# Rescheduling of the last block's Winograd operand sums, casts and convolution steps, plus the branch-B layer-norm jobs of the other blocks

A Trainium2 kernel in raw Bass, reviewed for correctness before it was run.

## The reference

~~~python
import jax, jax.numpy as jnp
from jax import lax
import numpy as np
D_MODEL = 1024
BATCH = 1
SEQ = 2048
DEPTH = 1
DEC_BATCH = 1
DEC_SEQ = 64
PAST_LEN = 1024
CHUNK = 64
N_BRANCH = 4
W_BR = D_MODEL // 2
GMLP_CHUNK = 128
GMLP_HEADS = 4
GMLP_HD = W_BR // GMLP_HEADS
CONV_K = 31
POOL_WINDOWS = (2, 4, 8, 16)
POOL_GROUPS = len(POOL_WINDOWS)
POOL_GD = W_BR // POOL_GROUPS
POOL_STATE = max(POOL_WINDOWS) - 1
SHORT_K = 3
N_PARTS = 12
N_IN = N_PARTS * W_BR + N_BRANCH * D_MODEL
SPLITS = tuple(W_BR * i for i in range(1, N_PARTS + 1))
EPS = 1e-6
kernel_name = 'hybrid_gated_branch_streaming_step'
def rmsnorm(x, g):
    xf = x.astype(jnp.float32)
    r = lax.rsqrt(jnp.mean(xf * xf, axis=-1, keepdims=True) + EPS)
    return (xf * r).astype(x.dtype) * g
def layernorm(x, g, b):
    xf = x.astype(jnp.float32)
    mu = jnp.mean(xf, axis=-1, keepdims=True)
    var = jnp.mean(jnp.square(xf - mu), axis=-1, keepdims=True)
    return ((xf - mu) * lax.rsqrt(var + EPS)).astype(x.dtype) * g + b
def causal_depthwise(ext, w):
    c = ext.shape[-1]
    return lax.conv_general_dilated(ext, w[:, None, :].astype(ext.dtype), window_strides=(1,),
                                    padding='VALID', dimension_numbers=('NWC', 'WIO', 'NWC'),
                                    feature_group_count=c)
def gmlp_spatial(u, v, w_s, b_s):
    bsz, t, _ = v.shape
    ln = min(t, GMLP_CHUNK)
    n = t // ln
    mask = jnp.tril(jnp.ones((ln, ln), v.dtype))
    w = w_s[:, :ln, :ln] * mask
    vc = v.reshape(bsz, n, ln, GMLP_HEADS, GMLP_HD)
    mixed = jnp.einsum('hts,bnshc->bnthc', w, vc) + b_s[:, :ln].T[None, None, :, :, None]
    return u * mixed.reshape(bsz, t, W_BR)
def multiscale_pool(ext, start_pos, pool_w, pool_scale):
    bsz = ext.shape[0]
    t = ext.shape[1] - POOL_STATE
    xf = ext.astype(jnp.float32)
    cs = jnp.concatenate([jnp.zeros_like(xf[:, :1]), jnp.cumsum(xf, axis=1)], axis=1)
    pos = start_pos + jnp.arange(t)
    x_tok = xf[:, POOL_STATE:]
    outs = []
    for g, w in enumerate(POOL_WINDOWS):
        sl = slice(g * POOL_GD, (g + 1) * POOL_GD)
        hi = cs[:, POOL_STATE + 1:, sl]
        lo = cs[:, POOL_STATE + 1 - w:POOL_STATE + 1 - w + t, sl]
        cnt = jnp.minimum(pos + 1, w).astype(jnp.float32)[None, :, None]
        outs.append((hi - lo) / cnt - x_tok[:, :, sl])
    p = jnp.stack(outs, axis=2).astype(ext.dtype)
    p = jnp.einsum('btgc,gcd->btgd', p, pool_w).reshape(bsz, t, W_BR)
    return p * pool_scale
def trunk(x, conv_states, pool_states, short_states, start_pos, g_pre, g_post, w_in, b_gate,
          ln_v_g, ln_v_b, w_s, b_s, conv_b_w, conv_b_bias, ln_b_g, ln_b_b, pool_w, pool_scale,
          conv_d_w, w_branch, w_out):
    bsz, t, _ = x.shape
    new_conv, new_pool, new_short, v_rows = [], [], [], []
    for l in range(DEPTH):
        h = rmsnorm(x, g_pre[l])
        proj = h @ w_in[l]
        (a_u, a_v, a_z, b_a, b_b, b_z, c_x, c_z, d_b, d_c, d_x, d_z,
         gate_logits) = jnp.split(proj, SPLITS, axis=-1)
        v_n = layernorm(a_v, ln_v_g[l], ln_v_b[l])
        out_a = gmlp_spatial(a_u, v_n, w_s[l], b_s[l]) * jax.nn.silu(a_z)
        glu = b_a * jax.nn.sigmoid(b_b)
        ext_b = jnp.concatenate([conv_states[l], glu], axis=1)
        cb = causal_depthwise(ext_b, conv_b_w[l]) + conv_b_bias[l]
        out_b = jax.nn.silu(layernorm(cb, ln_b_g[l], ln_b_b[l])) * jax.nn.silu(b_z)
        ext_c = jnp.concatenate([pool_states[l], c_x], axis=1)
        out_c = multiscale_pool(ext_c, start_pos, pool_w[l], pool_scale[l]) * jax.nn.silu(c_z)
        ext_d = jnp.concatenate([short_states[l], d_c * d_x], axis=1)
        out_d = d_b * causal_depthwise(ext_d, conv_d_w[l]) * jax.nn.silu(d_z)
        gates = jax.nn.sigmoid(gate_logits + b_gate[l]).reshape(bsz, t, N_BRANCH, D_MODEL)
        merged = gates[:, :, 0] * (out_a @ w_branch[l, 0])
        merged = merged + gates[:, :, 1] * (out_b @ w_branch[l, 1])
        merged = merged + gates[:, :, 2] * (out_c @ w_branch[l, 2])
        merged = merged + gates[:, :, 3] * (out_d @ w_branch[l, 3])
        y = merged @ w_out[l]
        x = x + rmsnorm(y, g_post[l])
        new_conv.append(ext_b[:, -(CONV_K - 1):])
        new_pool.append(ext_c[:, -POOL_STATE:])
        new_short.append(ext_d[:, -(SHORT_K - 1):])
        v_rows.append(v_n)
    return x, jnp.stack(new_conv), jnp.stack(new_pool), jnp.stack(new_short), jnp.stack(v_rows)
def setup_inputs(seed: int = 0) -> dict:
    key = jax.random.key(seed)
    ks = jax.random.split(key, 22)
    n = jax.random.normal
    f32 = jnp.float32
    return {
        'x_prompt': n(ks[0], (BATCH, SEQ, D_MODEL), f32),
        'x_sample': n(ks[1], (DEC_BATCH, DEC_SEQ, D_MODEL), f32),
        'state_conformer_conv': 0.5 * n(ks[2], (DEPTH, DEC_BATCH, CONV_K - 1, W_BR), f32),
        'state_pool': n(ks[3], (DEPTH, DEC_BATCH, POOL_STATE, W_BR), f32),
        'state_short_conv': 0.5 * n(ks[4], (DEPTH, DEC_BATCH, SHORT_K - 1, W_BR), f32),
        'g_pre': 1.0 + 0.05 * n(ks[5], (DEPTH, D_MODEL), f32),
        'g_post': 1.0 + 0.05 * n(ks[6], (DEPTH, D_MODEL), f32),
        'w_in': n(ks[7], (DEPTH, D_MODEL, N_IN), f32) * D_MODEL ** -0.5,
        'b_gate': 0.02 * n(ks[8], (DEPTH, N_BRANCH * D_MODEL), f32),
        'ln_v_g': 1.0 + 0.05 * n(ks[9], (DEPTH, W_BR), f32),
        'ln_v_b': 0.02 * n(ks[10], (DEPTH, W_BR), f32),
        'w_s': n(ks[11], (DEPTH, GMLP_HEADS, GMLP_CHUNK, GMLP_CHUNK), f32) * GMLP_CHUNK ** -0.5,
        'b_s': 1.0 + 0.1 * n(ks[12], (DEPTH, GMLP_HEADS, GMLP_CHUNK), f32),
        'conv_b_w': n(ks[13], (DEPTH, CONV_K, W_BR), f32) * CONV_K ** -0.5,
        'conv_b_bias': 0.02 * n(ks[14], (DEPTH, W_BR), f32),
        'ln_b_g': 1.0 + 0.05 * n(ks[15], (DEPTH, W_BR), f32),
        'ln_b_b': 0.02 * n(ks[16], (DEPTH, W_BR), f32),
        'pool_w': n(ks[17], (DEPTH, POOL_GROUPS, POOL_GD, POOL_GD), f32) * POOL_GD ** -0.5,
        'pool_scale': 1.0 + 0.1 * n(ks[18], (DEPTH, W_BR), f32),
        'conv_d_w': n(ks[19], (DEPTH, SHORT_K, W_BR), f32) * SHORT_K ** -0.5,
        'w_branch': n(ks[20], (DEPTH, N_BRANCH, W_BR, D_MODEL), f32) * W_BR ** -0.5,
        'w_out': n(ks[21], (DEPTH, D_MODEL, D_MODEL), f32) * D_MODEL ** -0.5,
    }
def reference(x_prompt, x_sample, state_conformer_conv, state_pool, state_short_conv, g_pre, g_post,
              w_in, b_gate, ln_v_g, ln_v_b, w_s, b_s, conv_b_w, conv_b_bias, ln_b_g, ln_b_b,
              pool_w, pool_scale, conv_d_w, w_branch, w_out):
    assert x_sample.shape[1] <= CHUNK
    weights = (g_pre, g_post, w_in, b_gate, ln_v_g, ln_v_b, w_s, b_s, conv_b_w, conv_b_bias,
               ln_b_g, ln_b_b, pool_w, pool_scale, conv_d_w, w_branch, w_out)
    bp = x_prompt.shape[0]
    dt = x_prompt.dtype
    zc = jnp.zeros((DEPTH, bp, CONV_K - 1, W_BR), dt)
    zp = jnp.zeros((DEPTH, bp, POOL_STATE, W_BR), dt)
    zs = jnp.zeros((DEPTH, bp, SHORT_K - 1, W_BR), dt)
    y_prompt, conv_p, pool_p, short_p, _ = trunk(x_prompt, zc, zp, zs, 0, *weights)
    y_sample, conv_s, pool_s, short_s, v_s = trunk(x_sample, state_conformer_conv, state_pool,
                                                   state_short_conv, PAST_LEN, *weights)
    return (y_prompt, y_sample, conv_p, pool_p, short_p, conv_s, pool_s, short_s, v_s)
_drawn_inputs = setup_inputs
def setup_inputs(seed=0):
    import zlib
    import numpy as np
    out = dict(_drawn_inputs(seed))
    spreads = {}
    factors = {'state_short_conv': 8.768,
     'b_gate': 8.0,
     'ln_v_b': 2.725,
     'conv_b_bias': 6.788,
     'ln_b_g': 3.954,
     'ln_b_b': 23.286,
     'state_pool': 3.302,
     'pool_scale': 3.015,
     'b_s': 3.374}
    for name, (base, spread) in spreads.items():
        noise = np.random.default_rng([zlib.crc32(name.encode()), seed]).standard_normal(out[name].shape)
        drawn = base * np.exp(spread * noise) if base else spread * noise
        out[name] = __import__('jax').numpy.asarray(drawn.astype(out[name].dtype))
    for name, factor in factors.items():
        out[name] = (out[name] * factor).astype(out[name].dtype)
    return out
~~~

## The kernel before

This version passed the check below.

Parts that the change does not touch are left out, as marked.

~~~python
import concourse.bass as bass
from concourse import mybir
F32 = mybir.dt.float32
F32R = mybir.dt.float32r
ALU = mybir.AluOpType
ACT = mybir.ActivationFunctionType
P = 128
DM = 1024
WB = 512
SEQ = 2048
DEC = 64
KT = DM // P
CT = WB // P
CK = 31
CH = CK - 1
PH = 15
SH = 2
EPS = 1e-6
BLK = 512
NBLK = SEQ // BLK
WMAX = BLK + DEC
RING = 4
AHEAD = RING - 1
SECTIONS = [("B", 8), ("V", 4), ("C", 8), ("M", 8), ("G0", 16), ("D", 16), ("G1", 16),
            ("G2", 12), ("Z", 4), ("G2b", 4), ("G3", 16), ("O", 8)]
GATED = {"G0": (0, 0), "G1": (1, 0), "G2": (2, 0), "G2b": (2, 6), "G3": (3, 0)}
# ... lines 27 to 32 left out
UPB, MAIN = _u, _m
NU = UPB * NBLK
SEVEN = [("G0", 3), ("D", 8), ("G1", 4), ("G2", 4), ("Z", 2), ("G3", 4)]
PAIRS = [(n, q) for n, c in SEVEN for q in range(c)]
PAIR_TILE = [MAIN0["G2b"] if (n, q) == ("G2", 3) else MAIN0[n] + 2 * (q + (n == "G0")) for n, q in PAIRS]
PAIR_CHUNK = [0]
for _n, _q in PAIRS:
    PAIR_CHUNK.append(PAIR_CHUNK[-1] + (9 if _n[0] == "G" else 7))
NPAIR = len(PAIRS)
NCHUNK = PAIR_CHUNK[-1]
SEVEN_AT = UNIT0["G0"] + 4
SEVEN_UNITS = UNIT0["O"] - SEVEN_AT
SEVEN_SIGS = 42
CHUNKS = 8
TOK = 2
N1 = WMAX - TOK * P
TURN = (NCHUNK - 1) % CHUNKS // 2 + 1
SUM_AT = [0, 2, 4, 6, 8, 10, 12, 14, 16, 18, 20, 24, 26]
A_U, A_V, A_Z, B_A, B_B, B_Z, C_X, C_Z, D_B, D_C, D_X, D_Z = range(12)
BRANCHES = [2, 0, 3, 1]
OUTBUF = [0, 1, 0, 1]
COLS = {}
# ... lines 55 to 60 left out
NCOLS = _o
# ... lines 62 to 82 left out
SIDE = side_jobs()
def build(nc, x_t, w_main, w_branch, cols, rows, bs_rows, ws_t, mask_t, pool_w, ident_in,
          st_conv, st_pool, st_short, x_tok_in, y_t, y_tok, conv_p, pool_p, short_p, conv_s, pool_s,
          short_s, v_s):
    at = [0]
    def sb(name, shape, dt=F32, addr=None):
        n = 4
        for s in shape[1:]:
# ... lines 91 to 113 left out
    s_parts = nc.dram_tensor("s_parts", (NPAIR, P, 2, 4 * WB), F32).ap()
    split_main = nc.dram_tensor("split_main", (MAIN, P, 2, DM), F32).ap()
    split_branch = nc.dram_tensor("split_branch", (4 * KT, P, 2, WB), F32).ap()
    GL = CH + BLK + CH + DEC
# ... lines 118 to 122 left out
    EL = PH + BLK + PH + DEC + 2
# ... lines 124 to 155 left out
    mean_mat = sb("mean_mat", [P, P])
    col = sb("col", [P, NCOLS])
    halo_g, halo_c, halo_d = (sb(f"halo_{n}", [P, CT, w]) for n, w in (("g", CH), ("c", PH), ("d", SH)))
    smp_g, smp_c, smp_d = (sb(f"smp_{n}", [P, CT, w]) for n, w in (("g", CH), ("c", PH), ("d", SH)))
    stats = sb("stats", [P, 8, 6])
    mv = sb("mv", [P, 8, 2])
    msq = sb("msq", [P, 8])
    rstd = sb("rstd", [P, 8])
    rstd_hi = sb("rstd_hi", [P, 8], F32R)
    rstd_lo = sb("rstd_lo", [P, 8])
    nhalf = sb("nhalf", [P, 8])
    part = CT * WMAX // 2 * 4
    t_at = [raw_at, raw_at + part, raw_at + 2 * part] + [xr_at + n * part for n in range(4)] + [bs_at]
    t_hi, t_lo, t_sum = {}, {}, {}
    for n, t in enumerate((1, 2, 3, 4)):
        t_hi[t] = sb(f"t_hi{t}", [P, CT, WMAX // 2], F32R, addr=t_at[2 * n])
        t_lo[t] = sb(f"t_lo{t}", [P, CT, WMAX // 2], F32R, addr=t_at[2 * n + 1])
        t_sum[t] = sb(f"t_sum{t}", [P, CT, WMAX // 2], addr=t_at[2 * n + 1])
    assert at[0] <= nc.sbuf_usable_end, (at[0], nc.sbuf_usable_end)
    acc = nc.alloc_psum_tensor("acc", [P, 2, 2, 512], F32).ap()
    side = nc.alloc_psum_tensor("side", [P, 2, 1024], F32).ap()
    sem = nc.alloc_semaphore
    w_landed = [sem(f"w_landed{s}") for s in range(RING)]
    w_hi_done, w_lo_done = sem("w_hi_done"), sem("w_lo_done")
    first_loaded = sem("first_loaded")
# ... lines 181 to 236 left out
    def side_pieces(j):
        return [(0, BLK), (BLK, DEC)] if j == NBLK - 1 else [(0, BLK)]
    def c1(name, i=0):
        return col[:, bass.ds(COLS[name] + i, 1)]
    def f(ap):
        return ap.bitcast(F32)
    TPB = BLK // P
    EARLY = 6
# ... lines 245 to 250 left out
    HALF = WMAX // 2
# ... lines 252 to 264 left out
    def s_pair(j, it):
# ... lines 266 to 270 left out
        return None, None
    def unrolled(eng, j, start, end, body):
        if j:
            for i in range(start, end):
# ... lines 275 to 277 left out
    END_TILES = [(0, P), (P, P), (2 * P, N1 - 2 * P)]
# ... lines 279 to 281 left out
    Y_GROUPS = [(0, CT), (CT, KT)]
    def v_tile(t):
        return side[:, t // 2, t % 2 * 512:t % 2 * 512 + WB]
    def load_x(eng, j):
        for b in range(KT // 2):
            eng.dma_start(xr[:, 2 * b:2 * b + 2, 0:width(j)],
                          x_t[:, 2 * b:2 * b + 2, j * BLK:j * BLK + width(j)]).then_inc(x_loaded[b], 16)
    def each(eng, start, end, body):
        if end - start == 1:
            body(start)
# ... lines 292 to 532 left out
    def _(act):
# ... lines 534 to 597 left out
        def sigmoid_and_copy(j, u, r, q, par, bias=0.0):
            sigmoid(j, u, r, q, par, z_sig_ready, bias)
            act.activation(tv(zc[par], j), accv(r % 2, j), ACT.Copy).then_inc(acc_free[r % 2], 1)
        def load_xres(j):
            act.dma_start(xr[:, :, 0:width(j)], x_t[:, :, j * BLK:j * BLK + width(j)]).then_inc(xres_loaded, 16)
# ... lines 603 to 616 left out
        for k in range(KT):
            act.wait_ge(x_loaded[k // 2], 16)
            act.activation(xg_hi(k), xr[:, k, 0:BLK], ACT.Copy, scale=c1("g_pre", k)).then_inc(xg_hi_done, 1)
        hi(1, 1, DM)
        for k in range(KT):
# ... lines 622 to 629 left out
        for j in range(NBLK):
# ... lines 631 to 634 left out
            for r in range(8):
                u = u0 + r
                tick(j, u, r, u)
                if j == 0 and r < EARLY:
                    done(u)
                    act.activation(raw(u), acc[:, r % 2, 0, :], ACT.Copy).then_inc(acc_free[r % 2], 1)
                    for k in {2: (0, 1), 3: (2, 3, 4, 5), 4: (6, 7)}.get(r, ()):
                        h_part(0, k)
# ... lines 643 to 658 left out
            for r in range(4):
# ... lines 660 to 662 left out
                if last and r == 3:
                    act.activation(v_smp[0:DEC, :], acc[0:DEC, 1, 0, :], ACT.Copy).then_inc(acc_free[1], 1)
                else:
                    act.drain().then_inc(acc_free[r % 2], 1)
            u0 = ub + UNIT0["C"]
            for r in range(8):
# ... lines 669 to 671 left out
                if r % 4 < 2:
# ... lines 673 to 676 left out
                    for n, (t0, m, c0, b, a0) in enumerate(pcs):
                        ins = act.activation(ext[c % 2][:, c0:c0 + m], acc[:, r % 2, b, a0:a0 + m], ACT.Copy)
                    ins.then_inc(acc_free[r % 2], 1)
                else:
                    sigmoid_and_copy(j, u, r, q0 + 4 + c, c % 2)
                s_cast(j, (UNIT0["C"] + r) // 4, r % 4)
            u0 = ub + UNIT0["M"]
            for r in range(8):
# ... lines 685 to 687 left out
                if r % 2 == 0:
                    done(u)
                    if j * 8 + c >= 2:
                        act.wait_ge(cpy_used, j * 8 + c - 1)
                    act.activation(tv(cpy[c % 2], j), accv(0, j), ACT.Copy).then_inc(acc_free[0], 1)
                else:
                    sigmoid_and_copy(j, u, r, q0 + 8 + c, c % 2)
# ... lines 695 to 698 left out
            def gates(name, qg):
                u0, n = ub + UNIT0[name], dict(SECTIONS)[name] // 4
                ph, m0 = GATED[name]
                def body(i, like=0):
                    for r in range(4):
                        tick(j, u0 + i * 4 + r, r, u0 + like * 4 + r)
                        if r % 2 == 0:
                            m = i * 2 + r // 2
                            sigmoid(j, u0 + i * 4 + r, r, q0 + qg + m, (r // 2) % 2, acc_free[0],
                                    c1("b_gate", BRANCHES[ph] * KT + m0 + m))
                            if j:
                                s_cast(j, UNIT0[name] // 4 + i, r)
                if last:
                    act.wait_ge(v_stored, 16)
                    t_cast(1)
                    body(0)
                    for t in (2, 3, 4):
                        t_cast(t)
                    return
                if n > 1:
                    unrolled(act, j, 0, n - 1, body)
                body(n - 1, n - 1)
            gates("G0", 12)
            u0 = ub + UNIT0["D"]
            def body_d(i, par, like):
                for r in range(4):
                    u = u0 + i * 4 + r
                    tick(j, u, r, u0 + like * 4 + r)
                    if r == 0:
                        done(u)
                        act.wait_ge(cpy_used, i + (j * 8 + 4 - 1))
                        act.activation(tv(cpy[par], j), accv(0, j), ACT.Copy).then_inc(acc_free[0], 1)
                    if r == 0:
                        s_cast(j, UNIT0["D"] // 4 + i, r)
                    if r == 3:
                        sigmoid_and_copy(j, u, r, q0 + 20 + i, par)
            if last:
                act.wait_ge(sig_used, q0 + 14)
                seven_pairs()
            else:
                for i in range(4):
                    body_d(i, i % 2, i)
                act.wait_ge(cpy_used, j * 8 + 8)
                load_x(act, j + 1)
                gates("G1", 24)
                gates("G2", 32)
            u0 = ub + UNIT0["Z"]
            for r in range(0 if last else 4):
                tick(j, u0 + r, r, u0 + r)
                act.wait_ge(ln_ready, j * CT + r + 1)
                act.wait_ge(sig_used, q0 + 38 + 2 * r - 1)
                act.activation(sig[0][:, 0:width(j)], cb[:, r, 0:width(j)], ACT.Sigmoid,
                               bias=c1("ln_b", r), scale=c1("ln_g", r)).then_inc(lnsig_ready, 1)
                done(u0 + r)
                act.wait_ge(sig_used, q0 + 38 + 2 * r)
                act.activation(tv(sig[1], j), accv(r % 2, j), ACT.Sigmoid).then_inc(z_sig_ready, 1)
                act.activation(tv(zc[1], j), accv(r % 2, j), ACT.Copy).then_inc(acc_free[r % 2], 1)
            if not last:
                gates("G2b", 46)
                gates("G3", 48)
            u0 = ub + UNIT0["O"]
            if last:
                for u in range(u0, u0 + KT):
                    m = u - u0
                    done(u)
                    act.wait_ge(sig_used, q0 + 56 + m - 1)
                    act.activation(sig[m % 2][:, 0:N1], acc[:, m % 2, 0, 0:N1], ACT.Square).then_inc(sq_ready, 1)
                    act.activation(yT[:, m, 0:N1], acc[:, m % 2, 0, 0:N1], ACT.Copy,
                                   scale=c1("g_post", m)).then_inc(acc_free[m % 2], 1)
                    if u == u0:
                        act.wait_ge(v_stored, 16)
# ... lines 770 to 778 left out
            for r in range(8):
                u = u0 + r
                tick(j, u, r, u)
                done(u)
                act.wait_ge(sig_used, q0 + 56 + r - 1)
                act.activation(tv(sig[r % 2], j), accv(r % 2, j), ACT.Square).then_inc(sq_ready, 1)
                act.activation(tv(yT[:, r, :], j), accv(r % 2, j), ACT.Copy,
                               scale=c1("g_post", r)).then_inc(acc_free[r % 2], 1)
                h_part(j + 1, r)
        j = NBLK - 1
# ... lines 789 to 795 left out
    def _(dve):
        msqs = [0]
        def rstd_sum(j, k, half=False):
# ... lines 799 to 807 left out
            dve.drain().then_inc(side_free, 1)
        def rstd_diag(j, half=False, split=True):
            dve.wait_ge(rstd_ready, msqs[0])
            n = len(END_TILES) if half else n_tok(j)
# ... lines 812 to 825 left out
        def add_square(dst, sq, w, first):
            if first:
                dve.tensor_copy(dst[:, 0:w], sq[:, 0:w])
            else:
                dve.tensor_tensor(dst[:, 0:w], dst[:, 0:w], sq[:, 0:w], ALU.add)
        def x_scaled(j, k, job):
            w = width(j)
            dve.scalar_tensor_tensor(xr[:, k, 0:w], xr[:, k, 0:w], c1("g_pre", k), side[:, job % 2, 0:w],
                                     ALU.mult, ALU.mult).then_inc(xs_ready, 1)
        def y_chunk(j, m, job):
            w = width(j)
            dve.tensor_tensor(yT[:, m, 0:w], yT[:, m, 0:w], side[:, job % 2, 0:w], ALU.mult)
# ... lines 838 to 898 left out
        for j in range(NBLK):
# ... lines 900 to 960 left out
            dve.drain()
            dve.tensor_scalar(msq[:, 0:TPB], mv[:, 0:TPB, 1], EPS, None, ALU.add).then_inc(msq_ready, 1)
            msqs[0] += 1
            dve.wait_ge(rstd_ready, msqs[0])
# ... lines 965 to 971 left out
            if last:
# ... lines 973 to 976 left out
                dve.drain()
                dve.tensor_scalar(msq[0:DEC, 0:1], mv[0:DEC, TPB, 1:2], EPS, None, ALU.add).then_inc(msq_ready, 1)
                msqs[0] += 1
                dve.wait_ge(rstd_ready, msqs[0])
# ... lines 981 to 1016 left out
            for i in range(2):
# ... lines 1018 to 1036 left out
                if last:
                    conv_step(j, 8 + 2 * i)
                    conv_step(j, 9 + 2 * i)
            def t_sums(*steps):
                ht = [[f(h)[:, c0:c0 + CT, s:s + HALF] for h in (h_hi, h_lo)]
                      for c0, s in ((0, 0), (0, HALF), (CT, 0), (CT, HALF))]
# ... lines 1043 to 1045 left out
                for t, n in steps:
# ... lines 1047 to 1053 left out
                    if n == len(more):
                        ins.then_inc(t_summed, 1)
            def t_low(t):
                dve.wait_ge(t_hi_done, t)
                dve.tensor_tensor(t_lo[t][:, :, :], t_sum[t][:, :, :], f(t_hi[t])[:, :, :],
                                  ALU.subtract).then_inc(t_lo_done, 1)
            for c in range(CT):
                u = ub + UNIT0["M"] + 2 * c
# ... lines 1062 to 1069 left out
                                             bs_bc[:, c, 0:DEC], ALU.mult, ALU.add)
                dve.drain().then_inc(side_free, 1)
                ready_at(0, u // 2)
                dve.tensor_tensor(tmp[:, 0:w], tmp[:, 0:w], cpy[c % 2][:, 0:w], ALU.mult)
                dve.drain().then_inc(cpy_used, 1)
                dve.wait_ge(z_sig_ready, j * 16 + 4 + c + 1)
                ready_at(1, u // 2)
                dve.tensor_tensor(tmp[:, 0:w], tmp[:, 0:w], sig[c % 2][:, 0:w], ALU.mult)
                dve.drain()
                dve.tensor_tensor(tmp[:, 0:w], tmp[:, 0:w], zc[c % 2][:, 0:w], ALU.mult)
                dve.drain().then_inc(sig_used, 1)
                result(j, 1, c)
                if last:
                    conv_step(j, 12 + c)
                    if c in (1, 2):
                        t_sums(*{1: ((1, 0), (1, 1)), 2: ((1, 2),)}[c])
                elif c % 2:
                    conv_step(j, 4 + c // 2)
            wn = width(min(j + 1, NBLK - 1))
            def merge(ph, start, end, conv_at=None, after=()):
                u0 = ub + UNIT0[f"G{ph}"]
                if ph == 2 and start == 3:
                    u0 = ub + UNIT0["G2b"] - 12
                def body(i):
                    for r in range(2):
                        m = i * 2 + r
                        half = i * 2 + (u0 // 2 + r)
                        ready_at(0, half)
                        dve.wait_ge(acc_done, i * 4 + (u0 + 2 * r + 2))
                        dst = merged[:, bass.ds(m, 1), 0:w].rearrange("p o w -> p (o w)")
                        if ph == 0:
                            dve.tensor_tensor(tv(dst, j), accv(1, j), tv(sig[r], j),
                                              ALU.mult).then_inc(acc_free[1], 1)
                            dve.drain().then_inc(sig_used, 1)
                        else:
                            dve.tensor_tensor(tv(tmp, j), accv(1, j), tv(sig[r], j),
                                              ALU.mult).then_inc(acc_free[1], 1)
                            dve.drain().then_inc(sig_used, 1)
                            dve.tensor_tensor(dst, dst, tmp[:, 0:w], ALU.add)
# ... lines 1109 to 1132 left out
                else:
                    unrolled(dve, int(last), start, end, body)
            def pair_sums(p, between=None):
                n = PAIR_CHUNK[p]
                bank = banks(p)
# ... lines 1138 to 1155 left out
                if p == NPAIR - 1:
                    dve.drain().then_inc(acc_done, SEVEN_UNITS)
                    for s in range(2):
                        dve.drain().then_inc(acc_free[s], SEVEN_UNITS // 2)
            def seven_merge(p, t):
                name, q = PAIRS[p]
# ... lines 1162 to 1173 left out
                if name == "G3":
                    split_merged(m)
            def ln_sum():
                dve.drain()
                dve.tensor_tensor(sq_y[:, 0:w], cb[:, 0, 0:w], cb[:, 1, 0:w], ALU.add)
                for c in (2, 3):
                    dve.drain()
                    ins = dve.tensor_tensor(sq_y[:, 0:w], sq_y[:, 0:w], cb[:, c, 0:w], ALU.add)
                ins.then_inc(sums_ready, 1)
            def ln_centre(k):
                dve.wait_ge(side_done, k + 1)
                for c in range(CT):
                    dve.tensor_tensor(cb[:, c, 0:w], cb[:, c, 0:w], side[:, k % 2, 0:w], ALU.subtract)
                dve.drain().then_inc(side_free, 1)
            def ln_squares(c0, c1_):
                for c in range(c0, c1_):
                    dve.drain()
                    if c == 0:
                        dve.tensor_tensor(sq_y[:, 0:w], cb[:, 0, 0:w], cb[:, 0, 0:w], ALU.mult)
                    else:
                        dve.tensor_tensor(tmp[:, 0:w], cb[:, c, 0:w], cb[:, c, 0:w], ALU.mult)
                        dve.drain()
                        ins = dve.tensor_tensor(sq_y[:, 0:w], sq_y[:, 0:w], tmp[:, 0:w], ALU.add)
                if c1_ == CT:
                    ins.then_inc(sums_ready, 1)
            def ln_scale(k):
                dve.wait_ge(side_done, k + 3)
                for c in range(CT):
                    dve.tensor_tensor(cb[:, c, 0:w], cb[:, c, 0:w], side[:, (k + 2) % 2, 0:w],
                                      ALU.mult).then_inc(ln_ready, 1)
                dve.drain().then_inc(side_free, 1)
            def seven_gates(k):
                p = [n for n, _ in PAIRS].index("G1")
                for q in range(4):
                    pair_sums(p + q)
                    for t in range(2):
                        conv_step(j, 22 + 2 * q + t)
                        seven_merge(p + q, t)
                p += 4
                pair_sums(p)
                conv_step(j, 30)
                ln_sum()
                for t in range(2):
                    seven_merge(p, t)
                pair_sums(p + 1, lambda: ln_centre(k))
                ln_squares(0, CT)
                for t in range(2):
                    seven_merge(p + 1, t)
                pair_sums(p + 2, lambda: rstd_sum(j, k + 1))
                rstd_diag(j)
                for t in range(2):
                    seven_merge(p + 2, t)
                pair_sums(p + 3, lambda: ln_scale(k))
                for t in range(2):
                    for c in (2 * t, 2 * t + 1):
                        dve.wait_ge(lnsig_ready, j * CT + c + 1)
                        dve.tensor_scalar(cb[:, c, 0:w], cb[:, c, 0:w], c1("ln_g", c), c1("ln_b", c),
                                          ALU.mult, ALU.add)
# ... lines 1232 to 1248 left out
                for q in range(4):
                    pair_sums(p + q)
                    for t in range(2):
                        seven_merge(p + q, t)
                dve.drain().then_inc(sig_used, SEVEN_SIGS)
            def split_merged(m):
                b, c = m // CT, m % CT
                src, hi, lo = merged[:, m, 0:w], merged_hi[b][:, c, 0:w], merged_lo[b][:, c, 0:w]
                dve.tensor_copy(hi, src)
                dve.drain()
                dve.tensor_tensor(lo, src, f(hi), ALU.subtract).then_inc(merge_ready, 1)
            if last:
                t_sums((2, 0), (2, 1), (3, 0), (3, 1), (3, 2))
                t_low(1)
                merge(0, 0, 1, after={0: lambda: t_sums((4, 0), (4, 1)), 1: lambda: [t_low(t) for t in (2, 3, 4)]})
            else:
                merge(0, 0, 4, conv_at=6)
            def body_d(i, par):
                u = ub + UNIT0["D"]
                e = ext[0]
                dve.tensor_copy(e[:, 0:SH], halo_d[:, i, :])
                if last:
                    dve.tensor_copy(e[:, SH + BLK:2 * SH + BLK], smp_d[:, i, :])
                half = u // 2 + 2 * i
                ready_at(0, half)
                dve.wait_ge(acc_done, u + 4 * i + 2)
                for t0, m, c0, b, a0 in pieces(j, SH):
                    ins = dve.tensor_tensor(e[:, c0:c0 + m], acc[:, 1, b, a0:a0 + m], cpy[par][:, t0:t0 + m],
                                            ALU.mult)
                ins.then_inc(acc_free[1], 1)
                dve.drain().then_inc(cpy_used, 1)
                for tap in range(3):
                    for t0, m, c0 in segments(j, SH):
# ... lines 1282 to 1290 left out
                dve.wait_ge(acc_done, u + 4 * i + 3)
                dve.tensor_tensor(tv(tmp, j), accv(0, j), tv(tmp, j), ALU.mult).then_inc(acc_free[0], 1)
                conv_step(j, 14 + 2 * i)
                dve.wait_ge(z_sig_ready, j * 16 + 8 + i + 1)
# ... lines 1295 to 1325 left out
                dve.wait_ge(pair_sig, sigs_before(p + 1) + 1)
                dve.drain()
                dve.tensor_tensor(tmp[:, :], tmp[:, :], sig[0][:, :], ALU.mult)
                dve.drain()
                dve.tensor_tensor(tmp[:, :], tmp[:, :], zc[1][:, :], ALU.mult)
                dve.drain().then_inc(pair_used, 2)
                result(j, 0, i)
            if last:
                dve.drain()
                for q in range(3):
                    pair_sums(q)
                    for t in range(2):
                        conv_step(j, 16 + 2 * q + t)
                        seven_merge(q, t)
                for i in range(CT):
                    seven_d(i)
                seven_gates(SIDE["L", j])
            else:
                for i in range(CT):
                    body_d(i, i % 2)
                merge(1, 0, 4, conv_at=22)
                k = SIDE["L", j]
                def last_step():
                    conv_step(j, 30)
                    ln_sum()
                merge(2, 0, 1, after={0: last_step})
                ln_centre(k)
                ln_squares(0, 2)
                merge(2, 1, 2, after={2: lambda: ln_squares(2, 4)})
                rstd_sum(j, k + 1)
                merge(2, 2, 3, after={4: lambda: rstd_diag(j)})
                ln_scale(k)
                for c in range(CT):
                    u = ub + UNIT0["Z"] + c
                    dve.wait_ge(lnsig_ready, j * CT + c + 1)
                    dve.tensor_scalar(cb[:, c, 0:w], cb[:, c, 0:w], c1("ln_g", c), c1("ln_b", c), ALU.mult, ALU.add)
                    dve.drain()
                    dve.tensor_tensor(tmp[:, 0:w], cb[:, c, 0:w], sig[0][:, 0:w], ALU.mult)
                    dve.drain().then_inc(sig_used, 1)
                    dve.wait_ge(z_sig_ready, j * 16 + 12 + c + 1)
                    ready_at(u % 2, u // 2)
                    dve.tensor_tensor(tmp[:, 0:w], tmp[:, 0:w], sig[1][:, 0:w], ALU.mult)
                    dve.drain()
# ... lines 1369 to 1376 left out
                merge(3, 1, 2)
                dve.wait_ge(side_done, SIDE["H", j + 1] + 2)
                merge(3, 2, 4)
                dve.drain().then_inc(side_free, 1)
# ... lines 1381 to 1387 left out
            dve.drain().then_inc(sumsq_ready, 1)
        def y_pair(m, job):
            dve.tensor_tensor(yT[:, m:m + 2, 0:N1], yT[:, m:m + 2, 0:N1],
                              side[:, job % 2, 0:N1].unsqueeze(1).to_broadcast([P, 2, N1]), ALU.mult)
# ... lines 1392 to 1394 left out
        def tok_half(t, hf):
            dve.wait_ge(acc_done, NU + 2 * t + hf + 1)
            dve.bn_stats(stats[:, 2 * t + hf, :], acc[:, t, hf, :])
            if hf:
# ... lines 1399 to 1402 left out
                dve.drain()
                dve.tensor_scalar(msq[:, 0:1], msq[:, 0:1], EPS, None, ALU.add).then_inc(msq_ready, 1)
                msqs[0] += 1
            dve.tensor_tensor(y_g[:, t, hf * WB:(hf + 1) * WB], acc[:, t, hf, :], g_tok[:, hf * WB:(hf + 1) * WB],
# ... lines 1407 to 1418 left out
        for s in range(2):
            dve.wait_ge(acc_free[s], NU // 2)
        tok_half(0, 0)
        dve.wait_ge(side_done, k + 2)
# ... lines 1423 to 1432 left out
    def _(pe):
        skipped = [0]
        def weights_ready(j, u, slot):
            if j == 0:
                pe.wait_ge(w_lo_done, u + 1)
            else:
                pe.wait_ge(w_landed[slot], (u - slot - skipped[0]) * (16 // RING) + 16)
        def run_unit(j, u, half, r, rhs_hi, rhs_lo, nk, per_k=None):
            s, slot = r % 2, r % RING
            if not isinstance(half, int) or half >= 1:
                pe.wait_ge(acc_free[s], half)
            weights_ready(j, u, slot)
            for k in range(nk):
# ... lines 1446 to 1452 left out
            ins.then_inc(acc_done, 1)
        def section(j, name, start, end, body):
            u0 = j * UPB + UNIT0[name]
            if j == 0 and name == "B":
# ... lines 1457 to 1462 left out
        def slot_free(k):
            if not isinstance(k, int) or k >= 2:
                pe.wait_ge(side_free, k - 1)
        def sum_job(j, k, src, mean):
            slot_free(k)
            for t in range(n_tok(j)):
# ... lines 1469 to 1521 left out
        def early_unit(u):
            s, slot = u % 2, u % RING
            if u >= 2:
                pe.wait_ge(acc_free[s], u // 2)
            weights_ready(0, u, slot)
            for k in range(KT):
# ... lines 1528 to 1537 left out
        for j in range(NBLK):
# ... lines 1539 to 1541 left out
            for r in range(8):
# ... lines 1543 to 1545 left out
                else:
                    run_unit(j, u, u // 2, r, h_hi, h_lo, KT,
                             (lambda k: h_wait(j, k)) if r == (0 if j else EARLY) else None)
                if j and r == 1:
                    square_job(j - 1, SIDE["Y", j], sq_y)
# ... lines 1551 to 1558 left out
            uv = ub + UNIT0["V"]
            pe.wait_ge(side_free, SIDE["P", j])
            for r in range(4):
                weights_ready(j, uv + r, r)
# ... lines 1563 to 1568 left out
                if last:
                    if r == 0:
                        pe.wait_ge(acc_free[1], uv // 2)
                    for n, (k, c0, ht, wt) in enumerate(passes):
                        ins = pe.matmul(acc[0:DEC, 1, 0, :], ht[:, k, BLK:WMAX], wt[r][:, c0:c0 + WB],
# ... lines 1574 to 1595 left out
                u = ub + UNIT0["C"] + r
                run_unit(j, u, u // 2, r, h_hi, h_lo, KT)
                if r in (4, 5):
                    p_job(r - 4)
            for r in range(8):
                u = ub + UNIT0["M"] + r
                run_unit(j, u, u // 2, u % RING, h_hi, h_lo, KT)
                if r < 2:
                    p_job(2 + r)
                if r in (2, 4, 6):
                    m_job(r // 2 - 1)
            m_job(3)
            def gated(ph, start, end, job=None):
                b = OUTBUF[ph]
                def body(i, u, half):
                    for r in (0, 2):
                        run_unit(j, u + r, half + r // 2, r, h_hi, h_lo, KT)
                        if job and r == 0:
                            job()
                        run_unit(j, u + r + 1, half + r // 2, r + 1, out_hi[b], out_lo[b], CT)
                if start == 0:
                    pe.wait_ge(res_ready, 16 * j + 4 * ph + 4)
                if ph == 2 and start == 3:
                    body(0, ub + UNIT0["G2b"], (ub + UNIT0["G2b"]) // 2)
                else:
                    section(j, f"G{ph}", start, end, body)
            h11, h21, h22 = ([h[:, c0:c0 + CT, t0:t0 + HALF] for h in (h_hi, h_lo)]
                             for c0, t0 in ((0, 0), (CT, 0), (CT, HALF)))
            tt = {n: [t_hi[n], t_lo[n]] for n in t_hi}
            def landed(n):
                pe.wait_ge(chunk_landed[n % CHUNKS], 16 * (n // CHUNKS) + 16)
# ... lines 1627 to 1634 left out
            def branch_unit(n, b, m):
# ... lines 1636 to 1643 left out
                ins.then_inc(chunk_done, 1)
            def l_job(k, n):
                slot_free(k)
                pe.wait_ge(sums_ready, n)
                for t0, m in side_pieces(j):
                    ins = pe.matmul(side[:, k % 2, t0:t0 + m], mean_mat[:, :], sq_y[:, t0:t0 + m],
                                    start=True, stop=True)
                ins.then_inc(side_done, 1)
            def seven_pairs():
# ... lines 1653 to 1655 left out
                for p, (name, q) in enumerate(PAIRS):
                    n = PAIR_CHUNK[p]
                    bank = banks(p)
                    same = (name, q) != ("G1", 0) and (name != "D" or q == 0)
                    if p == 0:
                        pe.wait_ge(acc_free[0], u0 // 2)
                    elif same:
                        pe.wait_ge(pair_summed, 6 * p - 2)
                    else:
                        pe.wait_ge(pair_summed, 6 * p - 6)
                        pe.wait_ge(pair_used, 2 * PAIRS.index(("D", 0)))
                    product(n, h11, bank[0])
                    if p == 0:
                        pe.wait_ge(t_lo_done, 2)
                    elif same:
                        pe.wait_ge(pair_summed, 6 * p - 1)
                    product(n + 1, tt[2], bank[1])
                    if p == 0:
                        pe.wait_ge(acc_free[1], u0 // 2)
                        pe.wait_ge(t_lo_done, 3)
                    elif same:
                        pe.wait_ge(pair_summed, 6 * p)
                    product(n + 2, tt[3], bank[2])
                    if name == "G2" and q:
                        pe.wait_ge(pair_used, 2 * p)
                        if q == 1:
                            l_job(kl, 2 * j + 1)
                        elif q == 2:
                            pe.wait_ge(sums_ready, 2 * j + 2)
                            sum_job(j, kl + 1, sq_y, mean_mat[:, 0:1])
                        else:
                            row_job(j, kl + 2)
                    product(n + 3, tt[1], bank[3])
                    pe.wait_ge(p1_copied, p + 1)
                    product(n + 4, h21, bank[0])
                    pe.wait_ge(pair_summed, 6 * p + 1)
                    product(n + 5, h22, bank[1])
                    pe.wait_ge(pair_summed, 6 * p + 2)
                    if p == 0:
                        pe.wait_ge(t_lo_done, 4)
                    product(n + 6, tt[4], bank[2])
                    if name[0] == "G":
                        ph = GATED[name][0]
                        if q == 0:
                            pe.wait_ge(res_ready, 16 * j + 4 * ph + 4)
                        for t in range(2):
                            if p:
                                pe.wait_ge(pair_used, 2 * p - 1 + t)
                            if name == "G2" and q and t == (kl + q - 1) % 2:
                                pe.wait_ge(side_free, kl + q)
                            branch_unit(n + 7 + t, OUTBUF[ph], gate_unit(p, t))
            def body4(i, u, half):
                for r in range(4):
                    run_unit(j, u + r, half + r // 2, r, h_hi, h_lo, KT)
            if last:
                gated(0, 0, 1)
                seven_pairs()
            else:
                gated(0, 0, 4)
                section(j, "D", 0, 4, body4)
                gated(1, 0, 4)
                def ln_sum_job():
                    pe.wait_ge(sums_ready, 2 * j + 2)
                    sum_job(j, SIDE["L", j] + 1, sq_y, mean_mat[:, 0:1])
                gated(2, 0, 1)
                gated(2, 1, 2, lambda: l_job(SIDE["L", j], 2 * j + 1))
                gated(2, 2, 3, ln_sum_job)
                row_job(j, SIDE["L", j] + 2)
                section(j, "Z", 0, 1, body4)
                gated(2, 3, 4)
                gated(3, 0, 1)
                square_job(j + 1, SIDE["H", j + 1], sq_x)
                gated(3, 1, 2)
                row_job(j + 1, SIDE["H", j + 1] + 1)
                gated(3, 2, 4)
            def rhs_k(parts, k):
                return parts[k // CT][:, k % CT, :]
            def out_unit(u, m):
                s, slot = m % 2, m % RING
                pe.wait_ge(acc_free[s], u // 2)
                if not last:
                    weights_ready(j, u, slot)
# ... lines 1738 to 1753 left out
            def tok_tile(t, jobs=()):
                jobs = dict(jobs)
                pe.wait_ge(acc_free[t], NU // 2)
                for hf, ws_ in enumerate((w_near, w_far)):
                    for k in range(KT):
# ... lines 1759 to 1771 left out
_OUTS = [("y_t", (P, KT, SEQ + DEC - TOK * P)), ("y_tok", (P, TOK, DM)), ("conv_p", (P, CT, CH)), ("pool_p", (P, CT, PH)),
         ("short_p", (P, CT, SH)), ("conv_s", (P, CT, CH)), ("pool_s", (P, CT, PH)), ("short_s", (P, CT, SH)),
         ("v_s", (DEC, WB))]
def kernel(x_prompt, x_sample, state_conformer_conv, state_pool, state_short_conv, g_pre, g_post, w_in,
# ... lines 1776 to 1779 left out
    from concourse.bass_utils import run_bass_kernel_spmd
    def tiles_of(w, c0):
        k = w.shape[0] // P
        return w[:, c0:c0 + P].reshape(k, P, P).transpose(1, 0, 2).reshape(P, k * P)
# ... lines 1784 to 1834 left out
    for name, a in arrays.items():
        a = np.ascontiguousarray(a)
        ins[f"in_{name}"] = a
        args.append(nc.dram_tensor(f"in_{name}", a.shape, mybir.dt.from_np(a.dtype), kind="ExternalInput").ap())
    for name, shape in _OUTS:
        args.append(nc.dram_tensor(f"out_{name}", shape, F32, kind="ExternalOutput").ap())
# ... lines 1841 to 1853 left out
~~~

## The change

The change prepares the four operand sums of the last block's seven-product scheme earlier, so that PE waits less before `seven_pairs`. The second sum moves into the `raw` area so that DVE can compute it inside the M loop, and its high part moves to `xr`. The low parts are produced in the order in which PE consumes them, and some convolution steps slide later to make room. In the other blocks, the layer-norm sums and squares are no longer inside the G2 merges: they stand before or between them.

~~~diff
--- before.py
+++ after.py
@@ -164,9 +164,9 @@
     rstd_hi = sb("rstd_hi", [P, 8], F32R)
     rstd_lo = sb("rstd_lo", [P, 8])
     nhalf = sb("nhalf", [P, 8])
     part = CT * WMAX // 2 * 4
-    t_at = [raw_at, raw_at + part, raw_at + 2 * part] + [xr_at + n * part for n in range(4)] + [bs_at]
+    t_at = [raw_at, raw_at + part, xr_at, raw_at + 2 * part] + [xr_at + n * part for n in (1, 2, 3)] + [bs_at]
     t_hi, t_lo, t_sum = {}, {}, {}
     for n, t in enumerate((1, 2, 3, 4)):
         t_hi[t] = sb(f"t_hi{t}", [P, CT, WMAX // 2], F32R, addr=t_at[2 * n])
         t_lo[t] = sb(f"t_lo{t}", [P, CT, WMAX // 2], F32R, addr=t_at[2 * n + 1])
@@ -710,11 +710,16 @@
                                 s_cast(j, UNIT0[name] // 4 + i, r)
                 if last:
                     act.wait_ge(v_stored, 16)
                     t_cast(1)
-                    body(0)
-                    for t in (2, 3, 4):
-                        t_cast(t)
+                    act.wait_ge(cpy_used, j * 8 + 4)
+                    t_cast(2)
+                    for r in (0, 2):
+                        sigmoid(j, u0 + r, r, q0 + qg + r // 2, r // 2, acc_free[0],
+                                c1("b_gate", BRANCHES[ph] * KT + m0 + r // 2))
+                        if r == 0:
+                            t_cast(3)
+                            t_cast(4)
                     return
                 if n > 1:
                     unrolled(act, j, 0, n - 1, body)
                 body(n - 1, n - 1)
@@ -1078,12 +1083,11 @@
                 dve.drain()
                 dve.tensor_tensor(tmp[:, 0:w], tmp[:, 0:w], zc[c % 2][:, 0:w], ALU.mult)
                 dve.drain().then_inc(sig_used, 1)
                 result(j, 1, c)
-                if last:
+                if last and c < 3:
                     conv_step(j, 12 + c)
-                    if c in (1, 2):
-                        t_sums(*{1: ((1, 0), (1, 1)), 2: ((1, 2),)}[c])
+                    t_sums(*[((1, 0),), ((1, 1), (1, 2)), ((2, 0), (2, 1))][c])
                 elif c % 2:
                     conv_step(j, 4 + c // 2)
             wn = width(min(j + 1, NBLK - 1))
             def merge(ph, start, end, conv_at=None, after=()):
@@ -1184,19 +1188,17 @@
                 dve.wait_ge(side_done, k + 1)
                 for c in range(CT):
                     dve.tensor_tensor(cb[:, c, 0:w], cb[:, c, 0:w], side[:, k % 2, 0:w], ALU.subtract)
                 dve.drain().then_inc(side_free, 1)
-            def ln_squares(c0, c1_):
-                for c in range(c0, c1_):
+            def ln_squares():
+                dve.tensor_tensor(sq_y[:, 0:w], cb[:, 0, 0:w], cb[:, 0, 0:w], ALU.mult)
+                for c in (1, 2, 3):
+                    dve.tensor_tensor(tmp[:, 0:w], cb[:, c, 0:w], cb[:, c, 0:w], ALU.mult)
                     dve.drain()
-                    if c == 0:
-                        dve.tensor_tensor(sq_y[:, 0:w], cb[:, 0, 0:w], cb[:, 0, 0:w], ALU.mult)
-                    else:
-                        dve.tensor_tensor(tmp[:, 0:w], cb[:, c, 0:w], cb[:, c, 0:w], ALU.mult)
+                    ins = dve.tensor_tensor(sq_y[:, 0:w], sq_y[:, 0:w], tmp[:, 0:w], ALU.add)
+                    if c < 3:
                         dve.drain()
-                        ins = dve.tensor_tensor(sq_y[:, 0:w], sq_y[:, 0:w], tmp[:, 0:w], ALU.add)
-                if c1_ == CT:
-                    ins.then_inc(sums_ready, 1)
+                ins.then_inc(sums_ready, 1)
             def ln_scale(k):
                 dve.wait_ge(side_done, k + 3)
                 for c in range(CT):
                     dve.tensor_tensor(cb[:, c, 0:w], cb[:, c, 0:w], side[:, (k + 2) % 2, 0:w],
@@ -1215,9 +1217,9 @@
                 ln_sum()
                 for t in range(2):
                     seven_merge(p, t)
                 pair_sums(p + 1, lambda: ln_centre(k))
-                ln_squares(0, CT)
+                ln_squares()
                 for t in range(2):
                     seven_merge(p + 1, t)
                 pair_sums(p + 2, lambda: rstd_sum(j, k + 1))
                 rstd_diag(j)
@@ -1257,11 +1259,14 @@
                 dve.tensor_copy(hi, src)
                 dve.drain()
                 dve.tensor_tensor(lo, src, f(hi), ALU.subtract).then_inc(merge_ready, 1)
             if last:
-                t_sums((2, 0), (2, 1), (3, 0), (3, 1), (3, 2))
-                t_low(1)
-                merge(0, 0, 1, after={0: lambda: t_sums((4, 0), (4, 1)), 1: lambda: [t_low(t) for t in (2, 3, 4)]})
+                t_sums((3, 0), (3, 1), (3, 2))
+                def fourth_and_lows():
+                    t_sums((4, 0), (4, 1))
+                    for t in (2, 3, 1, 4):
+                        t_low(t)
+                merge(0, 0, 1, after={0: fourth_and_lows})
             else:
                 merge(0, 0, 4, conv_at=6)
             def body_d(i, par):
                 u = ub + UNIT0["D"]
@@ -1334,27 +1339,28 @@
                 dve.drain()
                 for q in range(3):
                     pair_sums(q)
                     for t in range(2):
-                        conv_step(j, 16 + 2 * q + t)
+                        conv_step(j, 15 + 2 * q + t)
                         seven_merge(q, t)
                 for i in range(CT):
                     seven_d(i)
+                conv_step(j, 21)
                 seven_gates(SIDE["L", j])
             else:
                 for i in range(CT):
                     body_d(i, i % 2)
                 merge(1, 0, 4, conv_at=22)
+                conv_step(j, 30)
+                ln_sum()
+                merge(2, 0, 1)
                 k = SIDE["L", j]
-                def last_step():
-                    conv_step(j, 30)
-                    ln_sum()
-                merge(2, 0, 1, after={0: last_step})
                 ln_centre(k)
-                ln_squares(0, 2)
-                merge(2, 1, 2, after={2: lambda: ln_squares(2, 4)})
+                ln_squares()
+                merge(2, 1, 2)
                 rstd_sum(j, k + 1)
-                merge(2, 2, 3, after={4: lambda: rstd_diag(j)})
+                rstd_diag(j)
+                merge(2, 2, 3)
                 ln_scale(k)
                 for c in range(CT):
                     u = ub + UNIT0["Z"] + c
                     dve.wait_ge(lnsig_ready, j * CT + c + 1)
@@ -1604,15 +1610,13 @@
                     p_job(2 + r)
                 if r in (2, 4, 6):
                     m_job(r // 2 - 1)
             m_job(3)
-            def gated(ph, start, end, job=None):
+            def gated(ph, start, end):
                 b = OUTBUF[ph]
                 def body(i, u, half):
                     for r in (0, 2):
                         run_unit(j, u + r, half + r // 2, r, h_hi, h_lo, KT)
-                        if job and r == 0:
-                            job()
                         run_unit(j, u + r + 1, half + r // 2, r + 1, out_hi[b], out_lo[b], CT)
                 if start == 0:
                     pe.wait_ge(res_ready, 16 * j + 4 * ph + 4)
                 if ph == 2 and start == 3:
@@ -1665,15 +1669,15 @@
                         pe.wait_ge(pair_summed, 6 * p - 6)
                         pe.wait_ge(pair_used, 2 * PAIRS.index(("D", 0)))
                     product(n, h11, bank[0])
                     if p == 0:
-                        pe.wait_ge(t_lo_done, 2)
+                        pe.wait_ge(t_lo_done, 1)
                     elif same:
                         pe.wait_ge(pair_summed, 6 * p - 1)
                     product(n + 1, tt[2], bank[1])
                     if p == 0:
                         pe.wait_ge(acc_free[1], u0 // 2)
-                        pe.wait_ge(t_lo_done, 3)
+                        pe.wait_ge(t_lo_done, 2)
                     elif same:
                         pe.wait_ge(pair_summed, 6 * p)
                     product(n + 2, tt[3], bank[2])
                     if name == "G2" and q:
@@ -1684,8 +1688,10 @@
                             pe.wait_ge(sums_ready, 2 * j + 2)
                             sum_job(j, kl + 1, sq_y, mean_mat[:, 0:1])
                         else:
                             row_job(j, kl + 2)
+                    if p == 0:
+                        pe.wait_ge(t_lo_done, 3)
                     product(n + 3, tt[1], bank[3])
                     pe.wait_ge(p1_copied, p + 1)
                     product(n + 4, h21, bank[0])
                     pe.wait_ge(pair_summed, 6 * p + 1)
@@ -1713,14 +1719,14 @@
             else:
                 gated(0, 0, 4)
                 section(j, "D", 0, 4, body4)
                 gated(1, 0, 4)
-                def ln_sum_job():
-                    pe.wait_ge(sums_ready, 2 * j + 2)
-                    sum_job(j, SIDE["L", j] + 1, sq_y, mean_mat[:, 0:1])
                 gated(2, 0, 1)
-                gated(2, 1, 2, lambda: l_job(SIDE["L", j], 2 * j + 1))
-                gated(2, 2, 3, ln_sum_job)
+                l_job(SIDE["L", j], 2 * j + 1)
+                gated(2, 1, 2)
+                pe.wait_ge(sums_ready, 2 * j + 2)
+                sum_job(j, SIDE["L", j] + 1, sq_y, mean_mat[:, 0:1])
+                gated(2, 2, 3)
                 row_job(j, SIDE["L", j] + 2)
                 section(j, "Z", 0, 1, body4)
                 gated(2, 3, 4)
                 gated(3, 0, 1)
~~~

## The check

The check is the build for the chip, then a run in the instruction-level simulator with its race detector on. The run must end, and the outputs must be finite and agree with the reference within bounds. The ways it can end:

A. it passes
B. a data race: two accesses to the same memory (SBUF, PSUM or DRAM) that nothing orders, a PSUM bank conflict among them
C. a semaphore race: a wait that different increments can meet, or an increment or clear that is not ordered with a wait and can change what the wait sees
D. deadlock or hang: instructions wait on each other for ever, whether the build finds the cycle, the simulator stops, or the run times out
E. NaN or inf turns up in an output or on the way
F. wrong values: finite, but they differ from the reference by more than the check allows
G. a read of memory that was never written or still holds another tile's data, or an access out of bounds
H. the build refuses the kernel: no space, an operand or instruction that the hardware rules do not allow, or a check of the builder such as low-precision accumulation
I. the chip stops the program with an error

## The review, before the run

**Operand buffers.** `t_sum[2]`/`t_lo[2]` now sit at `raw_at + 2 * part` and `t_hi[2]` at `xr_at`. The new `act.wait_ge(cpy_used, j * 8 + 4)` holds `t_cast(2)` until DVE has drained the c = 3 multiply of M. That multiply follows the read of the last spatial product, so PE and DVE are finished with that stage. The tile that may share `raw_at + 2 * part` is declared in omitted lines. DVE now writes there at c = 2, without the `v_stored` wait that ACT has. `t_sum[1]` was already written in the M loop at `raw_at + part`, so the area looks free. A small doubt stays.

**Sum order.** The steps run (1,0); (1,1),(1,2); (2,0),(2,1); (3,0..2); (4,0),(4,1). `t_summed` still rises in the order 1, 2, 3, 4. The lows, which overwrite the sums in place, come after all four sums, so no later sum reads an overwritten one.

**Semaphore counts.** The lows run 2, 3, 1, 4, so `t_lo_done` is 1 after tile 2, 2 after tile 3, 3 after tile 1 and 4 after tile 4. PE waits 1 before `tt[2]`, 2 before `tt[3]`, 3 before `tt[1]` and 4 before `tt[4]`. These match.

**Deadlock.** ACT issues sigmoid r = 0 before `t_cast(3)` and `t_cast(4)`. DVE merges half 0, forms sum 4, then waits for the casts. ACT's sigmoid r = 2 follows. No cycle appears. The dropped `tick` and `s_cast` calls should be empty in the last block: weights arrive already split there, and 25 pairs fit the 13 slots of each of two earlier blocks.

**Layer norm.** `ln_squares` drains before each add into `sq_y` and before `tmp` is written again. `ln_centre` has waited for PE's read of `sq_y`. For blocks 0–2, `sums_ready` reaches 2j+1 before `l_job` and 2j+2 before `sum_job`. PE's new order agrees with DVE's order.

**Convolution steps (least trust).** There are 31 taps and steps 0..30. The non-last schedule shows 4 and 5 in M, 6 onward in G0, 14 onward in D, 22 onward in G1, and then 30. In the last block, 8..11 precede M, so 0..7 must already be done in the omitted lines.

The intended new list for the last block is 12, 13, 14 in M, 15..20 over the three G0 pairs, 21 after `seven_d`, 22..29, then 30. That covers everything once.

The guard does not produce that list. The old code had `if last:` with `elif c % 2: conv_step(j, 4 + c // 2)` for the other blocks. The new guard is `if last and c < 3:` with the same `elif`. At j = 3, c = 3 the first test is false and `c % 2` is 1. The branch meant for non-last blocks therefore runs `conv_step(3, 4 + 1)`, which is step 5 a second time.

The body of `conv_step` is omitted. With one step per tap and `ln_sum` straight after step 30, it must accumulate into `cb`, so tap 5 counts twice for all 512 prompt columns and 64 sample columns of the last block. Nothing resets `cb` afterwards, because 15 follows.

**Size of the error.** Taps have scale 31^-0.5, so one extra tap changes the convolution by roughly 1/sqrt(31), or 18 per cent. Layer norm does not cancel a per-token pattern change, and `ln_b_g` is scaled by about 4. Branch B is one of four comparable branches, so the normalised y moves by several per cent. That reaches `y_sample` and the last quarter of `y_prompt`, and a kernel built on hi/lo splits should be held to far less. The state outputs and `v_s` stay right. All values stay finite, and likely no race or hang comes from the extra step.

**Build.** Tile sizes are unchanged and every address comes from the old set of eight, so space and alignment are as before.

Chances: A 4%, B 5%, C 1%, D 2%, E 0.5%, F 86%, G 1%, H 0.5%, I 0%.

Forecast: F.

## The result

The version gave wrong values.

~~~text
output 0 (1, 2048, 1024): relative error 3.025e-02 (under 2e-2 is asked for); farthest at (0, 1616, 682): 0.35871732234954834 for -0.3576977849006653
output 1 (1, 64, 1024): relative error 6.110e-02 (under 2e-2 is asked for); farthest at (0, 4, 955): -0.5022281408309937 for 0.0512564480304718
output 2 (1, 1, 30, 512): relative error 5.399e-07 (under 2e-2 is asked for); farthest at (0, 0, 17, 423): -1.4115769863128662 for -1.4115797281265259
output 3 (1, 1, 15, 512): relative error 4.472e-07 (under 2e-2 is asked for); farthest at (0, 0, 0, 405): -1.2042564153671265 for -1.204254150390625
output 4 (1, 1, 2, 512): relative error 7.968e-07 (under 2e-2 is asked for); farthest at (0, 0, 0, 224): -5.53059720993042 for -5.53060245513916
output 5 (1, 1, 30, 512): relative error 5.224e-07 (under 2e-2 is asked for); farthest at (0, 0, 16, 378): 1.250915765762329 for 1.2509129047393799
output 6 (1, 1, 15, 512): relative error 4.295e-07 (under 2e-2 is asked for); farthest at (0, 0, 3, 357): -2.495643138885498 for -2.4956459999084473
output 7 (1, 1, 2, 512): relative error 8.295e-07 (under 2e-2 is asked for); farthest at (0, 0, 0, 21): -4.7771501541137695 for -4.77715539932251
output 8 (1, 1, 64, 512): relative error 4.429e-07 (under 2e-2 is asked for); farthest at (0, 0, 60, 284): 0.3229771852493286 for 0.3229745030403137
~~~

## The repair

A later version passed the same check. Against the failing version:

~~~diff
--- before.py
+++ after.py
@@ -1081,19 +1081,19 @@
                 ready_at(1, u // 2)
                 dve.tensor_tensor(tmp[:, 0:w], tmp[:, 0:w], sig[c % 2][:, 0:w], ALU.mult)
                 dve.drain()
                 dve.tensor_tensor(tmp[:, 0:w], tmp[:, 0:w], zc[c % 2][:, 0:w], ALU.mult)
                 dve.drain().then_inc(sig_used, 1)
                 result(j, 1, c)
                 if last and c < 3:
                     conv_step(j, 12 + c)
                     t_sums(*[((1, 0),), ((1, 1), (1, 2)), ((2, 0), (2, 1))][c])
-                elif c % 2:
+                elif not last and c % 2:
                     conv_step(j, 4 + c // 2)
             wn = width(min(j + 1, NBLK - 1))
             def merge(ph, start, end, conv_at=None, after=()):
                 u0 = ub + UNIT0[f"G{ph}"]
                 if ph == 2 and start == 3:
                     u0 = ub + UNIT0["G2b"] - 12
                 def body(i):
                     for r in range(2):
                         m = i * 2 + r
~~~

## Why

**The lines.** In the M loop on DVE, the guard had been `if last:`, with `elif c % 2:` as the branch for the other blocks. The change narrows the first test to `if last and c < 3:` and leaves `elif c % 2:` as it was. The `elif` used to be reached only when `last` was false. Now it is also reached when `last` is true and `c` is 3.

**The extra step.** The last block is j = 3, and `CT` is 4, so c runs from 0 to 3.
- At c = 0, 1 and 2 the first branch runs steps 12, 13 and 14.
- At c = 3 the first test is false and `3 % 2` is 1, so `conv_step(j, 4 + c // 2)` runs `conv_step(3, 5)`.

The rest of the new list for the last block already covers the later steps:
- 8 to 11 come before M.
- 15 to 20 come from `conv_step(j, 15 + 2 * q + t)`.
- 21 comes from `conv_step(j, 21)`.
- 22 to 29 and then 30 come in `seven_gates`.

Steps 0 to 7 of the last block are in lines left out. Step 5 must be among them, because the repaired version issues no step 5 in this loop and passes. The failing version therefore ran step 5 twice.

**How that becomes the message.** `conv_step` itself is left out. Its use points to accumulation into `cb`: there are 31 steps for `CK = 31` taps, and `ln_sum()` follows step 30. One contribution counted twice changes the convolution by roughly 1/sqrt(31), about 18 per cent. This reaches the output through branch B.

Only the last block is hit. It holds prompt tokens 1536 to 2047 and the 64 sample tokens. The farthest prompt element is at token 1616, inside that range.

If the relative error is a norm ratio, an error confined to a quarter of the tokens is halved over the whole output. Half of 6.110e-02 is 3.055e-02, close to the 3.025e-02 reported for output 0. Outputs 2 to 8 agree to better than 1e-6. They are the states and `v_s`, none of which depends on the convolution result.

**The repair.** It changes one line, `elif c % 2:` to `elif not last and c % 2:`. At j = 3, c = 3 neither branch now runs, so each step is issued once. This removes the duplicate itself and leaves the check as it was.

Nothing else in the change was touched, and the repaired version passed. The moved `t_at` addresses, the new order of `t_cast` and `t_low`, the `t_lo_done` counts and the layer-norm reordering are therefore not the cause.

**Not settled.** The body of `conv_step` is not printed. Which tap step 5 stands for, and exactly how it writes `cb`, are inferred. The definition of the relative error is not printed either.

## On a chip

The fault would do the same harm on a chip: the extra step is ordinary DVE work in the program, so it would give finite wrong values in the last 512 prompt tokens and all the sample tokens, with nothing in the shown code to raise an error. This rests on the kernel's code; a run on a chip is not shown.

## The review in hindsight

The review was right. The deciding step was to write out the intended list of convolution steps for the last block and then evaluate the guard at j = 3, c = 3: "the first test is false and `c % 2` is 1". It also foresaw that the states and `v_s` would stay right and that y would move by several per cent, and the run shows 6.110e-02 on the sample output.

One remark was loose. The review said that "a kernel built on hi/lo splits should be held to far less". The bound turned out to be 2e-2, and output 0 exceeded it by about half. The margin was thinner than the review implied, probably since the prompt error is diluted by three correct blocks.

## What to carry to other kernels

When a condition in an `if`/`elif` chain is narrowed, list the cases it no longer takes and evaluate the next branch for each of them; a branch that relied on the old test needs that test written out. When accumulation steps are moved about a schedule, write down every index issued on each path and check that each appears exactly once. A duplicate on one path can show as a modest error: here the prompt output, three of whose four blocks were unaffected, showed about half the error of the sample output, while the states agreed to better than 1e-6.
